# A change to a kernel

A Trainium2 kernel in Tile for eight cores. Each change is traced through the code before it is run; then its result is given, and at the end why.

## The inputs

From the reference program:

~~~python
D_MODEL = 1024
BATCH = 1
SEQ = 256
DEPTH = 2
CHUNK = 64
D_MIX = D_MODEL
D_MLSTM = D_MIX // 2
N_MLSTM_HEADS = 4
DH_MLSTM = D_MLSTM // N_MLSTM_HEADS
D_LRU = D_MIX - D_MLSTM
N_LRU_BLOCKS = 8
DB_LRU = D_LRU // N_LRU_BLOCKS
CONV_WIDTH = 4
LRU_C = 8.0
D_FF = 2816
N_EXPERTS = 8
TOP_K = 2
N_DENSE = (DEPTH + 1) // 2
N_MOE = DEPTH // 2
EPS = 1e-6
SPLITS = (D_MLSTM, 2 * D_MLSTM, 3 * D_MLSTM, 4 * D_MLSTM,
          4 * D_MLSTM + N_MLSTM_HEADS, 4 * D_MLSTM + 2 * N_MLSTM_HEADS,
          4 * D_MLSTM + 2 * N_MLSTM_HEADS + D_LRU)
D_IN = 4 * D_MLSTM + 2 * N_MLSTM_HEADS + 2 * D_LRU
kernel_name = 'hybrid_mlstm_rglru_moe_trunk'
~~~

The reference program's inputs, by name, type and shape, before any split over the cores:

~~~text
x: bfloat16 [1, 256, 1024]
c: bfloat16 [1, 1024]
w_ada: bfloat16 [2, 1024, 6144]
b_ada: bfloat16 [2, 6144]
g_norm_mix: bfloat16 [2, 1024]
g_norm_ffn: bfloat16 [2, 1024]
w_in: bfloat16 [2, 1024, 3080]
w_conv_qk: bfloat16 [2, 4, 1024]
b_conv_qk: bfloat16 [2, 1024]
b_gates: bfloat16 [2, 8]
w_conv_lru: bfloat16 [2, 4, 512]
b_conv_lru: bfloat16 [2, 512]
w_lru_a: bfloat16 [2, 8, 64, 64]
b_lru_a: bfloat16 [2, 512]
w_lru_x: bfloat16 [2, 8, 64, 64]
b_lru_x: bfloat16 [2, 512]
lru_lambda: bfloat16 [2, 512]
g_mix_out: bfloat16 [2, 1024]
w_out: bfloat16 [2, 1024, 1024]
w_ff_gate: bfloat16 [1, 1024, 2816]
w_ff_up: bfloat16 [1, 1024, 2816]
w_ff_down: bfloat16 [1, 2816, 1024]
w_router: bfloat16 [1, 1024, 8]
b_router: bfloat16 [1, 8]
w_exp_gate: bfloat16 [1, 8, 1024, 2816]
w_exp_up: bfloat16 [1, 8, 1024, 2816]
w_exp_down: bfloat16 [1, 8, 2816, 1024]
g_final: bfloat16 [1024]
~~~

## The kernel

This version passes the check below. Parts that the changes do not touch are left out, as marked.

~~~python
import math
import concourse.bass as bass
from concourse import mybir
BF = mybir.dt.bfloat16
F32 = mybir.dt.float32
AF = mybir.ActivationFunctionType
OP = mybir.AluOpType
AX = mybir.AxisListType
GROUPS = [list(range(8))]
ALL = ("core_a", "core_b", "hbm")
D = 1024
T = 256
FF = 2816
FFS = 352
EPS = 1e-6
NEG = -1e30
CAP = 96
SET6 = "natural_log_exp_and_others"
SET18 = "silu_and_others"
SETE = "exp_and_others"
FT = [(0, 128), (128, 128), (256, 96)]
def input_shard_spec():
# ... lines 23 to 43 left out
def kernel(tc, ins, outs):
    nc = tc.nc
    out = outs[0][0]
    V, S, P, G, SP = nc.vector, nc.scalar, nc.tensor, nc.gpsimd, nc.sync
    nc.scalar.preload_act_table_set(SET18)
    sp_pid = SP.partition_id()
    v_pid = V.partition_id()
    a_pid = S.partition_id()
    g_pid = G.partition_id()
    a_h = S.snap(a_pid // 2)
    g_h = G.snap(g_pid // 2)
    sp_h = SP.snap(sp_pid // 2)
    v_h = V.snap(v_pid // 2)
    v_half = V.snap(v_pid % 2)
    from contextlib import ExitStack
    with ExitStack() as es:
        cst = es.enter_context(tc.sbuf_pool(name="cst", bufs=1))
        wk = es.enter_context(tc.sbuf_pool(name="wk", bufs=1))
        big = es.enter_context(tc.sbuf_pool(name="big", bufs=33))
        pp = es.enter_context(tc.psum_pool(name="pp", bufs=8))
        def ps(shape, dt=F32):
            return pp.tile(shape, dt, name="ps", tag="ps")
        ET = mybir.EngineType
        es.enter_context(tc.manual_schedule(engines={ET.PE, ET.Activation, ET.DVE, ET.SP, ET.Pool}))
        def w2(shape, dt, name, bufs=None):
            tag = {"tg": "ri", "tu": "g2", "me": "sge", "fm": "u", "fb": "gl", "ig": "row", "fg": "row", "th": "sge", "fa": "row", "Bc": "row", "cr": "row", "Mr": "row", "mt": "row", "hsel": "Wt", "act0": "qk0", "act1": "qk1", "act2": "zp0"}.get(name, name)
            return wk.tile(shape, dt, name=name, tag=tag, bufs=bufs or (4 if tag == "row" else 2 if tag in ("ri", "sge", "g2", "mact", "selt") else 1))
        ident_src = cst.tile([128, 128], BF, name="onesb")
        onesb = ident_src
        prowA = cst.tile([16, 128], BF, name="prowA")
        prowA2 = cst.tile([10, 128], BF, name="prowA2")
        V.memset(prowA[:], 0.0)
        prow = cst.tile([40, 128], BF, name="prow")
        V.memset(prow[:], 0.0)
        def ld(dst, src, eng=None):
            return (eng or SP).dma_start(out=dst, in_=src)
        def after(d, gate):
            tc.add_manual_dep(d.ins, gate.ins.name, mybir.DependencyInfo(mybir.DependencyClass.Sync, mybir.DependencyReason.DATA), reason="gate")
            return d
        xmsg0 = cst.tile([128, 286], BF, name="xmsg0")
        xin = cst.tile([128, 2, 128], BF, name="xin")
        prowC = cst.tile([8, 128], BF, name="prowC")
# ... lines 86 to 88 left out
        ld(prowA[14:16, :], ins["g_norm_ffn"][:, :], S)
        ld(prowA[0:2, :], ins["b_ada"].rearrange("l (c f) -> (l c) f", c=6)[0:2, bass.ds(a_pid * 128, 128)], S)
        adaA = big.tile([128, 2, 8, 128], BF, name="adaA", tag="s4k")
        for i, ch in enumerate((0, 1)):
            ld(adaA[:, i], ins["w_ada"][0][:, bass.ds(sp_pid * 128 + 1024 * ch, 128)].rearrange("(k p) f -> p k f", p=128))
        ld(xmsg0[:, 278:286], ins["w_router"][0], S)
        for l in range(2):
            ld(xmsg0[:, 262 + 8 * l:270 + 8 * l], ins["w_in"][l][bass.ds(sp_pid * 128, 128), 2048:2056])
        adaB, adaC = [], []
        def load_ada(lst, l, n, base, i0, i1):
            for i in range(i0, i1):
                t = big.tile([128, 8, 256], BF, name=f"ada{l}_{i}", tag="s4k")
                ld(t[:], ins["w_ada"][l][:, bass.ds(sp_pid * n + (base + 256 * i), 256)].rearrange("(k p) f -> p k f", p=128))
                lst.append(t)
        wins, wouts = [], []
        def alloc_layer_in(l):
            wa = big.tile([128, 8, 256], BF, name=f"wina{l}", tag="s4k")
            wb = big.tile([128, 8, 194], BF, name=f"winb{l}", tag="s4k")
            wk_ = cst.tile([128, 8, 128], BF, name=f"wink{l}")
            wins.append((wa, wb, wk_))
        def load_layer_in(l, part, gate=None):
            src = ins["w_in"][l].rearrange("(k p) f -> p k f", p=128)
            wa, wb, wk_ = wins[l]
            if part == 0:
                g = [ld(wb[:, :, 0:128], src[:, :, bass.ds(sp_h * 128 + 1024, 128)]),
                     ld(wb[:, :, 128:192], src[:, :, bass.ds(sp_pid * 64 + 1536, 64)])]
            else:
                g = [ld(wa[:, :, 0:64], src[:, :, bass.ds(sp_pid * 64 + 2056, 64)]),
                     ld(wa[:, :, 64:128], src[:, :, bass.ds(sp_pid * 64 + 2568, 64)]),
                     ld(wa[:, :, 128:256], src[:, :, bass.ds(sp_h * 128, 128)]),
                     ld(wk_[:], src[:, :, bass.ds(sp_h * 128 + 512, 128)])]
            if gate is not None:
                after(g[0], gate)
        def load_layer_out(l):
            wo = cst.tile([128, 8, 128], BF, name=f"wout{l}")
            ld(wo[0:64], ins["w_out"][l, 0:512, :].rearrange("(r i) f -> i r f", i=64))
            ld(wo[64:128], ins["w_out"][l, 512:1024, :].rearrange("(r i) f -> i r f", i=64))
            wouts.append(wo)
        bgr = cst.tile([1, 16], BF, name="bgr")
# ... lines 128 to 131 left out
        onesf = cst.tile([128, 128], F32, name="onesf")
        V.memset(onesf[:], 1.0)
        identf = cst.tile([128, 128], F32, name="identf")
        G.affine_select(out=identf[:], in_=onesf[:], pattern=[[-1, 128]], compare_op=OP.is_equal, fill=0.0, base=0, channel_multiplier=1)
        identb = cst.tile([128, 128], BF, name="identb")
        G.affine_select(out=identb[:], in_=onesb[:], pattern=[[-1, 128]], compare_op=OP.is_equal, fill=0.0, base=0, channel_multiplier=1)
        cq = ins["w_conv_qk"].rearrange("l j f -> (l j) f")
        wlru = cst.tile([64, 2, 128], BF, name="wlru")
        ghm = cst.tile([1, 2, 64], BF, name="ghm")
        brr = cst.tile([1, 8], BF, name="brr")
        gfr = cst.tile([1, 128], BF, name="gfr")
# ... lines 143 to 146 left out
        ld(prow[34:36, 0:64], ins["lru_lambda"][:, :], G)
        ld(prow[0:8, :], cq[:, bass.ds(g_h * 128, 128)], G)
        ld(prow[8:16, :], cq[:, bass.ds(g_h * 128 + 512, 128)], G)
        ld(prow[16:18, :], ins["b_conv_qk"][:, bass.ds(g_h * 128, 128)], G)
        ld(prow[18:20, :], ins["b_conv_qk"][:, bass.ds(g_h * 128 + 512, 128)], G)
        ld(prow[36:38, 64:128], ins["g_mix_out"][:, bass.ds(g_pid * 64 + 512, 64)], G)
        def late_loads():
            ld(wlru[:, :, 0:64], ins["w_lru_a"].rearrange("l b d e -> (b d) l e"))
            ld(wlru[:, :, 64:128], ins["w_lru_x"].rearrange("l b d e -> (b d) l e"))
            ld(ghm[:], ins["g_mix_out"][:, bass.ds(sp_pid * 64, 64)][None, :, :])
            ld(gfr[:], ins["g_final"][None, :])
            ld(brr[:], ins["b_router"][:, :])
            ld(prowA2[0:4, :], ins["b_ada"][0, bass.ds(sp_pid * 512 + 2048, 512)].rearrange("(k p) -> k p", p=128))
            ld(prowA2[4:10, :], ins["b_ada"][1, bass.ds(sp_pid * 768, 768)].rearrange("(k p) -> k p", p=128))
        wfg, wfu, wfd = [], [], []
        def load_gu(dst, nm, gate=None):
            for k0, k1 in ((0, 5), (5, 8)):
                t = big.tile([128, k1 - k0, FFS], BF, name=f"{nm}{k0}", tag="s4k")
                d = ld(t[:], ins[nm][0].rearrange("(k p) f -> p k f", p=128)[:, k0:k1])
                if gate is not None and k0 == 0:
                    after(d, gate)
                dst += [t[:, k - k0, :] for k in range(k0, k1)]
        def load_ffn_rest(gate):
            load_gu(wfu, "w_ff_up", gate)
            for i0, i1 in ((0, 2), (2, 3)):
                t = big.tile([128, i1 - i0, D], BF, name=f"wfd{i0}", tag="s4k")
                for i in range(i0, i1):
                    o, n = FT[i]
                    ld(t[0:n, i - i0, :], ins["w_ff_down"][0, o:o + n, :])
                    wfd.append(t[:, i - i0, :])
        weg, weu, wed = [], [], []
        nexp = [0]
        def load_exp(n, gate=None):
            first = gate is not None
            for _ in range(n):
                i = nexp[0]
                if i >= 33:
                    return
                nexp[0] += 1
                j, w = i // 3, i % 3
                if w < 2:
                    wt, nm = ((weg, "w_exp_gate"), (weu, "w_exp_up"))[w]
                    t = big.tile([128, 8, 256], BF, name=f"{nm}{j}", tag="s4k")
                    wt.append(t)
                    d = ld(t[:], ins[nm][0, 0, :, 256 * j:256 * j + 256].rearrange("(k p) f -> p k f", p=128))
                else:
                    t = big.tile([128, 2, D], BF, name=f"wed{j}", tag="s4k")
                    d = ld(t[:], ins["w_exp_down"][0, 0, 256 * j:256 * j + 256, :].rearrange("(a p) f -> p a f", p=128))
                    wed.append(t)
                if first:
                    after(d, gate)
                    first = False
        upb = cst.tile([128, 128], BF, name="upb")
        G.affine_select(out=upb[:], in_=onesb[:], pattern=[[1, 128]], compare_op=OP.is_gt, fill=0.0, base=0, channel_multiplier=-1)
        maskp = cst.tile([128, 128], BF, name="maskp")
        V.memset(maskp[:], 0.0)
        G.affine_select(out=maskp[:], in_=maskp[:], pattern=[[1, 128]], compare_op=OP.is_ge, fill=-NEG, base=0, channel_multiplier=-1)
        zer = cst.tile([128, 1], F32, name="zer")
        V.memset(zer[:], 0.0)
        upf = cst.tile([128, 128], F32, name="upf")
        G.affine_select(out=upf[:], in_=onesf[:], pattern=[[1, 128]], compare_op=OP.is_ge, fill=0.0, base=0, channel_multiplier=-1)
        iota = cst.tile([128, CAP], F32, name="iota")
        G.iota(iota[:], pattern=[[1, CAP]], base=0, channel_multiplier=0, allow_small_or_imprecise_dtypes=True)
        qtr = cst.tile([128, 1], F32, name="qtr")
        V.memset(qtr[:], 0.25)
        epst = cst.tile([128, 1], F32, name="epst")
        V.memset(epst[:], EPS)
        bgc = cst.tile([1, 2, 194], BF, name="bgc")
# ... lines 215 to 217 left out
        condb = cst.tile([128, 8], BF, name="condb")
        S.activation(condb[:], pt[:, 0:8], AF.Silu)
        S.preload_act_table_set(SET6)
        parA = cst.tile([128, 16], F32, name="parA")
        def warm(n):
            pd = ps([128, T])
            for _ in range(n):
                P.matmul(pd[:, 0:T], lhsT=onesb[:], rhs=identf[:].bitcast(BF), start=True, stop=True)
        def allgather(dst, src, pat="R p f -> S p R f"):
            dst, src = (ap if ap.dtype == F32 else ap.bitcast(F32) for ap in (dst, src))
            with tc.collective(replica_groups=GROUPS, shared_outs=[dst], sems=1) as cc:
                n = cc.remote_dma_broadcast_einops(dst, src, remote_sem=cc.sems[0], repeat=pat)
                cc.wait_inc(cc.sems[0], n, acquire=[dst])
        def alltoall(dst, src, pat="R p S f -> S p R f"):
            with tc.collective(replica_groups=GROUPS, shared_outs=[dst], sems=1) as cc:
                n = cc.remote_dma_broadcast_einops(dst, src, remote_sem=cc.sems[0], rearrange=pat)
                cc.wait_inc(cc.sems[0], n, acquire=[dst])
        warm(8)
        own = cst.tile([128, 12], F32, name="own")
        def gemv(cols, pm):
            for i, w in enumerate(cols):
                for k in range(8):
                    P.matmul(pm[:, i:i + 1], lhsT=w[:, k, :], rhs=condb[:, k:k + 1], start=(k == 0), stop=(k == 7))
        mod0 = cst.tile([128, 48], F32, name="mod0")
        mod1 = cst.tile([128, 48], F32, name="mod1")
        def pick(l, c0, c1):
            m = (mod0, mod1)[l]
            V.tensor_copy(own[:, 6 * l + c0:6 * l + c1], m[:, 8 * c0:8 * c1].rearrange("p (c j) -> p c j", j=8)[:, :, bass.ds(v_pid, 1)].rearrange("p c j -> p (c j)"))
        Gs = cst.tile([128, 4], F32, name="Gs")
        def mkG(l, f):
            V.scalar_tensor_tensor(Gs[:, 2 * l + f:2 * l + f + 1], own[:, 6 * l + 3 * f + 1:6 * l + 3 * f + 2], 1.0, parA[:, 12 + 2 * f + l:13 + 2 * f + l], op0=OP.add, op1=OP.mult)
        m2 = cst.tile([128, 6], F32, name="m2")
        for l in range(2):
            V.tensor_copy(bgc[:, l, 192:193], bgr[:, bass.ds(v_h + 8 * l, 1)])
            V.tensor_copy(bgc[:, l, 193:194], bgr[:, bass.ds(v_h + (8 * l + 4), 1)])
        xT = cst.tile([128, T], F32, name="xT")
        px = ps([128, 2, 128], BF)
        for a in range(2):
            P.transpose(px[:, a, :], xin[:, a, :], identb[:])
        V.tensor_copy(xT[:], px[:].rearrange("p a t -> p (a t)"))
        sq0 = w2([128, T], BF, "sq")
        S.activation(sq0[:], xT[:], AF.Square)
        pt = ps([128, 32], BF)
        P.transpose(pt[:, 0:16], prowA[0:16, :], identb[0:16, 0:16])
        V.tensor_copy(parA[:], pt[:, 0:16])
        warm(2)
        pmA = ps([128, 2])
        gemv([adaA[:, 0], adaA[:, 1]], pmA)
        V.tensor_tensor(own[:, 0:2], pmA[:, 0:2], parA[:, 0:2], op=OP.add)
        mkG(0, 0)
        def send_x(gi):
            w = (286, 274, 262)[gi]
            msg = xmsg0 if gi == 0 else w2([128, w], BF, "xmsg")
            if gi:
                sq = w2([128, T], BF, "sq")
                S.activation(sq[:], xT[:], AF.Square)
            else:
                sq = sq0
            V.tensor_scalar(msg[:, 0:256], xT[:], Gs[:, gi:gi + 1], None, op0=OP.mult)
            pq = ps([128, 2])
            for a in range(2):
                P.matmul(pq[:, a:a + 1], lhsT=sq[:, 128 * a:128 * a + 128], rhs=onesb[:, 0:1], start=True, stop=True)
            c = (0, 3, 6)[gi]
            V.tensor_copy(msg[:, 256:258], own[:, c:c + 1].to_broadcast([128, 2]))
            if gi == 1:
                V.tensor_copy(msg[:, 262:274].bitcast(F32), m2[:, 0:6])
            last = V.tensor_copy(msg[:, 258:262].bitcast(F32), pq[:, 0:2])
            ev = wk.tile([128, 8, w], BF, name="xev", tag="ev", bufs=2)
            allgather(ev[:], msg[:])
            return ev, last
        ev, sent = send_x(0)
        load_layer_in(0, 1, sent)
        late_loads()
        pt = ps([128, 40], BF)
        P.transpose(pt[:, 0:40], prow[:, :], identb[0:40, 0:40])
        par = cst.tile([128, 40], F32, name="par")
        V.tensor_copy(par[:], pt[:, 0:40])
        sp_t = cst.tile([64, 2], F32, name="sp_t")
        S.activation(sp_t[:], par[0:64, 34:36], AF.Abs)
        S.activation(sp_t[:], sp_t[:], AF.Exp, scale=-1.0)
        S.activation(sp_t[:], sp_t[:], AF.Ln, bias=1.0)
        mxl = cst.tile([64, 2], F32, name="mxl")
        V.tensor_scalar(mxl[:], par[0:64, 34:36], -1.0, 0.0, op0=OP.mult, op1=OP.max)
        cs8 = cst.tile([64, 2], F32, name="cs8")
        V.tensor_tensor(cs8[:], mxl[:], sp_t[:], op=OP.add)
        V.tensor_scalar(cs8[:], cs8[:], -4.0, None, op0=OP.mult)
        nbl = cst.tile([128, 2], F32, name="nbl")
        V.tensor_scalar(nbl[:], par[:, 30:32], 0.5, None, op0=OP.mult)
        hgl = cst.tile([128, 2], F32, name="hgl")
        V.tensor_scalar(hgl[64:128, :], par[64:128, 36:38], 0.5, None, op0=OP.mult)
        wsum = cst.tile([128, 6], F32, name="wsum")
        V.tensor_reduce(wsum[:, 0:4], par[:, 0:16].rearrange("p (g j) -> p g j", j=4), axis=AX.X, op=OP.add)
        V.tensor_reduce(wsum[0:64, 4:6], par[0:64, 20:28].rearrange("p (g j) -> p g j", j=4), axis=AX.X, op=OP.add)
        def diags(l, E):
            dg = cst.tile([128, 2, 4, 128], BF, name="dg")
            dgl = cst.tile([64, 4, 64], BF, name="dgl")
            for j in range(4):
                c = 20 + 4 * l + j
                E.tensor_scalar(dgl[:, j, :], identb[0:64, 0:64], par[0:64, c:c + 1], None, op0=OP.mult)
            for gi in range(2):
                for j in range(4):
                    c = 8 * gi + 4 * l + j
                    E.tensor_scalar(dg[:, gi, j, :], identb[:], par[:, c:c + 1], None, op0=OP.mult)
            return dg, dgl
        ghb = cst.tile([128, 2, 64], F32, name="ghb")
        gfb = cst.tile([128, 128], F32, name="gfb")
        def late_rows():
            pg = ps([128, 128])
            P.matmul(pg[:, 0:128], lhsT=onesb[0:1, :], rhs=ghm[:].rearrange("p l f -> p (l f)"), start=True, stop=True)
            V.tensor_scalar(ghb[:].rearrange("p l f -> p (l f)"), pg[:, 0:128], 0.5, None, op0=OP.mult)
        def late_rows2():
            pg = ps([128, 128])
            P.matmul(pg[:, 0:128], lhsT=onesb[0:1, :], rhs=gfr[:], start=True, stop=True)
            V.tensor_copy(gfb[:], pg[:, 0:128])
        def pick_gates(ev, l):
            wb = wins[l][1]
            V.tensor_copy(wb[:, :, 192:193], ev[:, :, bass.ds(v_h + (262 + 8 * l), 1)])
            V.tensor_copy(wb[:, :, 193:194], ev[:, :, bass.ds(v_h + (266 + 8 * l), 1)])
        def rstd_ln(parts, n, name):
            ss = w2([128, 2], F32, name + "ss")
            g = V.tensor_reduce(ss[:], parts.rearrange("p r a -> p a r"), axis=AX.X, op=OP.add)
            lnv = w2([128, 2], F32, name + "ln")
            S.activation(lnv[:], ss[:], AF.Ln, scale=1.0 / n, bias=epst[:])
            return lnv, g
        def rstd_exp(lnv, name):
            rs = w2([128, 2], F32, name + "rs")
            S.activation(rs[:], lnv[:], AF.Exp, scale=-0.5)
            return rs
        def bcast_rows(col):
            pb = ps([128, T])
            for a in range(2):
                P.matmul(pb[:, 128 * a:128 * a + 128], lhsT=col[:, a:a + 1].to_broadcast([128, 128]), rhs=identf[:], start=True, stop=True)
            return pb
        def vo_shift(l, lhs):
            pr = ps([128, 194])
            for k in range(8):
                P.matmul(pr[:, 0:194], lhsT=lhs(k).to_broadcast([128, 128]), rhs=wins[l][1][:, k, :], start=(k == 0), stop=False)
            P.matmul(pr[:, 0:194], lhsT=onesb[0:1, :], rhs=bgc[:, l, :], start=False, stop=True)
            shv = w2([128, 194], F32, "shv")
            S.activation(shv[:], pr[:, 0:194], AF.Copy)
            return shv
        def mixer(l, ev, dgs, first=False, shv=None):
# ... lines 360 to 364 left out
            NT = T + 1
            pvo = []
            def z_vo(a):
                p = ps([128, 194])
                for k in range(8):
                    P.matmul(p[:, 0:194], lhsT=ev[:, k, 128 * a:128 * a + 128], rhs=wb[:, k, :], start=(k == 0), stop=(k == 7))
                pvo.append(p)
# ... lines 372 to 400 left out
            V.tensor_tensor(gl[64:128, :], px[64:128, 0:T], rb[64:128, :], op=OP.mult)
            V.scalar_tensor_tensor(cb[0:64, 2:3], sc[0:64, 2:3], wsum[0:64, 4 + l:5 + l], par[0:64, 28 + l:29 + l], op0=OP.mult, op1=OP.add)
            pz, zps, pcvs, ths, qk = [], [], [], [], []
            def z_qk(gi):
                pq = ps([128, NT])
                for k in range(8):
                    P.matmul(pq[:, 0:NT], lhsT=(wk_[:, k, :] if gi else wa[:, k, 128:256]), rhs=ev[:, k, 0:NT], start=(k == 0), stop=(k == 7))
                pz.append(pq)
            def zp_qk(gi):
                V.tensor_copy(sc[:, gi:gi + 1], pz[gi][:, T:NT])
                zp = w2([128, 3 + T], BF, f"zp{gi}")
                V.tensor_tensor(zp[:, 3:3 + T], pz[gi][:, 0:T], rb[:], op=OP.mult)
                V.tensor_scalar(zp[:, 0:3], sc[:, gi:gi + 1].to_broadcast([128, 3]), -1.0, None, op0=OP.mult)
                V.scalar_tensor_tensor(cb[:, gi:gi + 1], sc[:, gi:gi + 1], wsum[:, 2 * gi + l:2 * gi + l + 1], par[:, 16 + 2 * gi + l:17 + 2 * gi + l], op0=OP.mult, op1=OP.add)
                V.tensor_scalar(cbh[:, gi:gi + 1], cb[:, gi:gi + 1], 0.5, None, op0=OP.mult)
                zps.append(zp)
            def conv_qk(gi):
                pcv = ps([128, T])
                for j in range(4):
                    P.matmul(pcv[:, 0:T], lhsT=dg[:, gi, j, :], rhs=zps[gi][:, j:j + T], start=(j == 0), stop=(j == 3))
                th = w2([128, T], F32, "th")
                S.activation(th[:], pcv[:, 0:T], AF.Tanh, scale=0.5, bias=cbh[:, gi:gi + 1])
                S.activation(th[:], th[:], AF.Identity, bias=1.0)
                pcvs.append(pcv)
                ths.append(th)
            def silu_qk(gi):
                qt = w2([128, T], BF, f"qk{gi}")
                V.scalar_tensor_tensor(qt[:], pcvs[gi][:, 0:T], cb[:, gi:gi + 1], ths[gi][:], op0=OP.add, op1=OP.mult)
                qk.append(qt)
            z_qk(0)
            pcl = ps([64, T])
            for j in range(4):
                P.matmul(pcl[:, 0:T], lhsT=dgl[:, j, :], rhs=zl[:, j:j + T], start=(j == 0), stop=(j == 3))
            xcb = w2([64, T], BF, "xcb")
            S.activation(xcb[:], pcl[:, 0:T], AF.Identity, bias=cb[0:64, 2:3])
            glb = w2([128, T], F32, "glb")
            G.tensor_scalar(glb[64:128, :], gl[64:128, :], sc[64:128, 2:3], None, op0=OP.add)
            kk = math.sqrt(2.0 / math.pi)
            g2 = w2([128, T], F32, "g2")
            S.activation(g2[64:128, :], gl[64:128, :], AF.Square, bias=sc[64:128, 2:3])
            G.tensor_scalar(g2[64:128, :], g2[64:128, :], 0.044715 * kk, kk, op0=OP.mult, op1=OP.add)
            G.tensor_tensor(g2[64:128, :], g2[64:128, :], glb[64:128, :], op=OP.mult)
            so = w2([128, 2, 64], F32, "so")
            zp_qk(0)
            pB = ps([128, 2])
            P.matmul(pB[:, 0:1], lhsT=upf[:], rhs=lf[:, 0:1], start=True, stop=True)
            P.matmul(pB[:, 1:2], lhsT=upf[:], rhs=lf[:, 1:2], start=True, stop=False)
            P.matmul(pB[:, 1:2], lhsT=onesf[:], rhs=lf[:, 0:1], start=False, stop=True)
            cc = w2([128, 2], F32, "cc")
            V.tensor_tensor(cc[:], gif[:, 0, :], pB[:, 0:2], op=OP.subtract)
            cc_ = w2([128, 2], F32, "cc_")
            V.tensor_scalar(cc_[:], cc[:], -0.5 * math.log(128.0) - math.log(4.0), None, op0=OP.add)
            z_qk(1)
            for a in range(2):
                V.scalar_tensor_tensor(so[:, a, :], pvo[a][:, 128:192], rs[:, a:a + 1], shv[:, 128:192], op0=OP.mult, op1=OP.add)
            v1 = w2([128, 2, 129], BF, "v1")
            V.memset(v1[:, :, 128:129], 1.0)
            for a in range(2):
                V.scalar_tensor_tensor(v1[:, a, 0:128], pvo[a][:, 0:128], rs[:, a:a + 1], shv[:, 0:128], op0=OP.mult, op1=OP.add)
            S.activation(so[:], so[:], AF.Tanh, scale=0.5)
            pC = bcast_rows(cc)
            pri = ps([128, T])
            P.matmul(pri[:, 0:T], lhsT=wlru[:, l, :], rhs=xcb[:], start=True, stop=True)
            ri = w2([128, T], F32, "ri")
            S.activation(ri[:], pri[:, 0:T], AF.Tanh, scale=0.5, bias=nbl[:, l:l + 1])
            aa = w2([64, T], F32, "aa")
            S.activation(aa[:], ri[0:64, :], AF.Exp, scale=cs8[:, l:l + 1], bias=cs8[:, l:l + 1])
            a2 = w2([64, T], F32, "a2")
            G.tensor_scalar(a2[:], aa[:], 0.9999999, None, op0=OP.min)
            G.tensor_tensor(a2[:], a2[:], aa[:], op=OP.mult)
            zp_qk(1)
            Mr = w2([128, T], F32, "Mrep")
            V.tensor_tensor_scan(Mr[:], pC[:, 0:T], zer[:].to_broadcast([128, T]), 0.0, op0=OP.max, op1=OP.max)
            Wa = w2([128, 2, 128], F32, "Wa")
            V.tensor_tensor(Wa[:], Mr[:].rearrange("p (a t) -> p a t", a=2), maskp[:, None, :].to_broadcast([128, 2, 128]), op=OP.add)
            S.activation(g2[64:128, :], g2[64:128, :], AF.Tanh)
            conv_qk(0)
            silu_qk(0)
            xc = w2([64, T], F32, "xc")
            S.activation(xc[:], pcl[:, 0:T], AF.Identity, bias=cb[0:64, 2:3])
            G.tensor_scalar(g2[64:128, :], g2[64:128, :], 1.0, None, op0=OP.add)
            G.tensor_tensor(g2[64:128, :], g2[64:128, :], glb[64:128, :], op=OP.mult)
            pcol = ps([128, 2])
            for a in range(2):
                P.matmul(pcol[:, a:a + 1], lhsT=Mr[0:1, 128 * a:128 * a + 128], rhs=onesf[0:1, 0:1], start=True, stop=True)
            conv_qk(1)
            emn = w2([128, 2], F32, "emn")
            V.tensor_scalar(emn[:], pcol[:, 0:2], -40.0, None, op0=OP.max)
            silu_qk(1)
            qT, kT = qk
            pS = ps([128, 384])
            P.matmul(pS[:, 0:256], lhsT=kT[:, 0:128], rhs=qT[:, 0:256], start=True, stop=True)
            P.matmul(pS[:, 256:384], lhsT=kT[:, 128:256], rhs=qT[:, 128:256], start=True, stop=True)
            if first:
                late_rows()
            Wt = w2([128, 384], F32, "Wt")
            S.activation(Wt[:, 0:128], Wa[:, 0, :], AF.Exp, scale=-1.0, bias=cc_[:, 0:1])
            S.activation(Wt[:, 128:256], Mr[:, 128:256], AF.Exp, scale=-1.0, bias=cc_[:, 0:1])
            S.activation(Wt[:, 256:384], Wa[:, 1, :], AF.Exp, scale=-1.0, bias=cc_[:, 1:2])
            S.activation(emn[:], emn[:], AF.Exp, scale=-1.0)
            S.preload_act_table_set(SET6)
            Pt = w2([128, 384], BF, "Pt")
            V.tensor_tensor(Pt[:], pS[:, 0:384], Wt[:], op=OP.mult)
            S.activation(a2[:], a2[:], AF.Ln, scale=-0.25, bias=qtr[0:64, :])
            S.activation(a2[:], a2[:], AF.Exp, scale=0.5)
            pv = ps([128, 2, 129])
            P.matmul(pv[:, 0, :], lhsT=Pt[:, 0:128], rhs=v1[:, 0, :], start=True, stop=True)
            P.matmul(pv[:, 1, :], lhsT=Pt[:, 128:256], rhs=v1[:, 0, :], start=True, stop=False)
            P.matmul(pv[:, 1, :], lhsT=Pt[:, 256:384], rhs=v1[:, 1, :], start=False, stop=True)
            if first:
                pm2 = rest_gemv(0)
            else:
                warm(10)
            ssm = w2([128, 2], F32, "ssm")
            junk = w2([128, 128], F32, "junk")
            for a in range(2):
                S.activation(junk[:], pv[:, a, 0:128], AF.Square, accum_out=ssm[:, a:a + 1])
            u = w2([64, T], F32, "u")
            V.scalar_tensor_tensor(u[:], ri[64:128, :], 1.0, xc[:], op0=OP.add, op1=OP.mult)
            V.tensor_tensor(u[:], u[:], a2[:], op=OP.mult)
            dn = w2([128, 2], F32, "dn")
            V.tensor_tensor(dn[:], pv[:, :, 128], emn[:], op=OP.max)
            hs = w2([64, T], F32, "hs")
            V.tensor_tensor_scan(hs[:], aa[:], u[:], 0.0, op0=OP.mult, op1=OP.add)
            V.scalar_tensor_tensor(dn[:], pv[:, :, 128], -1.0, dn[:], op0=OP.mult, op1=OP.max)
            V.scalar_tensor_tensor(so[:], so[:], 1.0, ghb[:, l, None, :].to_broadcast([128, 2, 64]), op0=OP.add, op1=OP.mult)
            V.scalar_tensor_tensor(dn[:], dn[:], 128.0 * EPS, dn[:], op0=OP.mult, op1=OP.mult)
            V.scalar_tensor_tensor(ssm[:], dn[:], 1e-36, ssm[:], op0=OP.max, op1=OP.add)
            S.activation(ssm[:], ssm[:], AF.Ln, scale=1.0 / 128)
            S.activation(ssm[:], ssm[:], AF.Exp, scale=-0.5)
            V.scalar_tensor_tensor(g2[64:128, :], g2[64:128, :], 0.5, hs[:], op0=OP.mult, op1=OP.mult)
            sl = w2([128, T], BF, "sl")
            S.activation(sl[64:128, :], g2[64:128, :], AF.Square)
            msg = w2([128, 268], BF, "mmsg")
            hm = w2([128, 2, 64], BF, "hm")
            for a in range(2):
                V.scalar_tensor_tensor(hm[:, a, :], pv[:, a, bass.ds(v_half * 64, 64)], ssm[:, a:a + 1], so[:, a, :], op0=OP.mult, op1=OP.mult)
            pt_ = ps([64, 2, 128], BF)
            for a in range(2):
# ... lines 540 to 547 left out
            last = V.tensor_copy(msg[:, 256:260].bitcast(F32), pq[:, 0:2])
            return msg, last
        def finish_mixer(l, msg, mid):
            w = 268 if l == 0 else 260
            ev = wk.tile([128, 8, w], BF, name="mev", tag="ev", bufs=2)
            allgather(ev[:], msg[:, 0:w])
# ... lines 554 to 561 left out
            pm, pl = ps([128, T]), ps([128, T])
            for r in range(8):
                P.matmul(pm[:, 0:T], lhsT=wo[0:64, r, :], rhs=ev[0:64, r, 0:256], start=(r == 0), stop=(r == 7))
                P.matmul(pl[:, 0:T], lhsT=wo[64:128, r, :], rhs=ev[64:128, r, 0:256], start=(r == 0), stop=(r == 7))
                if r == 5:
                    pb = bcast_rows(rs)
            fb = w2([128, T], F32, "fb")
            S.activation(fb[:], pb[:, 0:T], AF.Copy, scale=own[:, 6 * l + 2:6 * l + 3])
            V.scalar_tensor_tensor(xT[:], pm[:, 0:T], own[:, 6 * l + 2:6 * l + 3], xT[:], op0=OP.mult, op1=OP.add)
            t = w2([128, T], F32, "fm")
            V.tensor_tensor(t[:], pl[:, 0:T], fb[:], op=OP.mult)
            V.tensor_tensor(xT[:], xT[:], t[:], op=OP.add)
            return gate
        dgs = diags(0, G)
        warm(14)
        load_ada(adaB, 0, 512, 2048, 0, 2)
        load_layer_out(0)
        load_ada(adaC, 1, 768, 0, 0, 3)
        load_gu(wfg, "w_ff_gate")
        parA2 = cst.tile([128, 10], F32, name="parA2")
        def rest_gemv(part):
            if part == 0:
                pt = ps([128, 10], BF)
                P.transpose(pt[:, 0:10], prowA2[:, :], identb[0:10, 0:10])
                V.tensor_copy(parA2[:], pt[:, 0:10])
            pm = ps([128, 6])
            gemv([t[:, :, 128 * i:128 * i + 128] for t in (adaC if part else adaB) for i in range(2)], pm)
            return pm
        msg, sent = mixer(0, ev, dgs, first=True)
        load_ffn_rest(sent)
        def mid0():
            alloc_layer_in(1)
            pick_gates(ev, 1)
            late_rows2()
            pm = rest_gemv(1)
            V.tensor_tensor(m2[:], pm[:, 0:6], parA2[:, 4:10], op=OP.add)
            warm(4)
        finish_mixer(0, msg, mid0)
        ev, sent = send_x(1)
        load_layer_in(1, 0, sent)
        load_layer_in(1, 1)
        load_layer_out(1)
        load_exp(2)
        dgs = diags(1, V)
        warm(11)
        lnv, gate = rstd_ln(ev[:, :, 258:262].bitcast(F32), D, "nrm")
        act = []
        rb = w2([128, T], F32, "rb")
        bff = cst.tile([128, 6], F32, name="bff")
        NT = T + 1
        for i, (o, n) in enumerate(FT):
            pgu = []
            for gi, wt in enumerate((wfg, wfu)):
                pg = ps([128, NT])
                pgu.append(pg)
                for k in range(8):
                    P.matmul(pg[0:n, 0:NT], lhsT=wt[k][:, o:o + n], rhs=ev[:, k, 0:NT], start=(k == 0), stop=(k == 7))
                if i == 0 and gi == 0:
                    pb = bcast_rows(lnv)
                    S.activation(rb[:], pb[:, 0:T], AF.Exp, scale=-0.5)
                    S.preload_act_table_set(SET18)
            tg = w2([128, T], F32, "tg")
            V.tensor_tensor(tg[0:n], pgu[0][0:n, 0:T], rb[0:n], op=OP.mult)
            V.tensor_copy(bff[0:n, 2 * i:2 * i + 1], pgu[0][0:n, T:NT])
            e = w2([128, T], F32, "sge")
            S.activation(e[0:n], tg[0:n], AF.Silu, bias=bff[0:n, 2 * i:2 * i + 1])
            tu = w2([128, T], F32, "tu")
            V.tensor_tensor(tu[0:n], pgu[1][0:n, 0:T], rb[0:n], op=OP.mult)
            V.tensor_copy(bff[0:n, 2 * i + 1:2 * i + 2], pgu[1][0:n, T:NT])
            at = w2([128, T], BF, f"act{i}", bufs=1)
            V.scalar_tensor_tensor(at[0:n], tu[0:n], bff[0:n, 2 * i + 1:2 * i + 2], e[0:n], op0=OP.add, op1=OP.mult)
            act.append(at)
        fmsg = cst.tile([128, 8, T], BF, name="fmsg", tag="am")
        pds = {}
        def down(c, i):
            o, n = FT[i]
            if i == 0:
                pds[c] = ps([128, T])
            P.matmul(pds[c][:, 0:T], lhsT=wfd[i][0:n, 128 * c:128 * c + 128], rhs=act[i][0:n, :], start=(i == 0), stop=(i == 2))
        for c in range(4):
            for i in range(2):
                down(c, i)
        for c in range(8):
            for i in range(2 if c < 4 else 0, 3):
                down(c, i)
            if c % 2:
                sent = S.activation(fmsg[:, c, :], pds[c][:, 0:T], AF.Copy)
            else:
                V.tensor_copy(fmsg[:, c, :], pds[c][:, 0:T])
        fev = cst.tile([128, 8, T], BF, name="fev", tag="ae")
        alltoall(fev[:], fmsg[:])
        load_exp(2, sent)
        S.preload_act_table_set(SET6)
        V.tensor_copy(mod1[:].rearrange("p (r m) -> p r m", r=8), ev[:, :, 262:274].bitcast(F32))
# ... lines 656 to 658 left out
        shb = cst.tile([128, 8], BF, name="shb")
        V.tensor_copy(shb[:], mod1[:, 0:8])
        shv1 = vo_shift(1, lambda k: shb[:, k:k + 1])
        warm(9)
        psum_f = ps([128, T])
        for r in range(8):
            P.matmul(psum_f[:, 0:T], lhsT=identb[:], rhs=fev[:, r, :], start=(r == 0), stop=(r == 7))
        V.scalar_tensor_tensor(xT[:], psum_f[:, 0:T], own[:, 5:6], xT[:], op0=OP.mult, op1=OP.add)
        ev, sent = send_x(2)
        load_exp(8, sent)
        warm(11)
        msg, sent = mixer(1, ev, dgs, shv=shv1)
        load_exp(2, sent)
        finish_mixer(1, msg, lambda: warm(11))
        em = cst.tile([128, 308], BF, name="em")
        xg = wk.tile([128, T], F32, name="xg", tag="gl")
# ... lines 675 to 677 left out
        wrf = cst.tile([128, 8], F32, name="wrf")
# ... lines 679 to 689 left out
        eev = wk.tile([128, 8, 308], BF, name="eev", tag="ev", bufs=2)
        allgather(eev[:], em[:])
        load_exp(33, sent)
        xtok = wk.tile([128, 2, 128], F32, name="xtok", tag="xc")
# ... lines 694 to 697 left out
        gtr = cst.tile([128, 128], F32, name="gtr")
# ... lines 699 to 701 left out
        brb = cst.tile([128, 8], F32, name="brb")
        V.tensor_copy(brb[:], pl[:, 128:136])
        warm(20)
        lgb = cst.tile([128, 8], F32, name="lgb")
        V.tensor_copy(gtr[:], pl[:, 0:128])
        st = eev[:, :, 256:308].bitcast(F32)
        red = cst.tile([128, 26], F32, name="red")
        V.tensor_reduce(red[:], st.rearrange("p r c -> p c r"), axis=AX.X, op=OP.add)
        rs2 = cst.tile([128, 2], F32, name="rs2")
# ... lines 711 to 713 left out
        lg = cst.tile([128, 2, 8], F32, name="lg")
        mx = cst.tile([128, 2, 8], F32, name="mx")
# ... lines 716 to 720 left out
        maskb2 = cst.tile([128, 2], BF, name="maskb2")
        V.tensor_tensor(maskb2[:], own_l, mx[:, :, 1], op=OP.is_ge)
        mask = cst.tile([128, 2], F32, name="mask")
        V.tensor_tensor(mask[:], own_l, mx[:, :, 1], op=OP.is_ge)
        mrs = cst.tile([128, 2], F32, name="mrs")
        V.tensor_tensor(mrs[:], mask[:], rs2[:], op=OP.mult)
        gd = cst.tile([128, 2, 2], F32, name="gd")
# ... lines 728 to 739 left out
        pos = cst.tile([128, 2], F32, name="pos")
        V.tensor_copy(pos[:], ppos[:, 0:2])
        cnt = cst.tile([1, 1], mybir.dt.int32, name="cnt")
        gate = cst.tile([128, 2], F32, name="gate")
        ymsg = cst.tile([128, 8, 2, 128], BF, name="ymsg", tag="am")
# ... lines 745 to 771 left out
            def down(j, at):
                for m in range(2):
                    for n in range(2):
                        P.matmul(py[n][:, 0:512], lhsT=at[:, m, :], rhs=wed[j][:, m, 512 * n:512 * n + 512], start=(j == 0 and m == 0), stop=(j == 10 and m == 1))
# ... lines 776 to 815 left out
        yev = cst.tile([128, 8, 256], BF, name="yev", tag="ae")
# ... lines 817 to 820 left out
        xf = wk.tile([128, 2, 128], F32, name="xf", tag="u")
# ... lines 822 to 824 left out
        om = cst.tile([128, 260], BF, name="om")
        ssf = cst.tile([128, 2], F32, name="ssf")
# ... lines 827 to 831 left out
        oev = wk.tile([128, 8, 260], BF, name="oev", tag="ev", bufs=2)
# ... lines 833 to 835 left out
        osb = cst.tile([128, 2, D], BF, name="osb", tag="am")
# ... lines 837 to 842 left out
~~~

## The check

Each version is built for the chip and then run in the instruction-level simulator with its race detector on. The run must end, and the outputs must be finite and agree with the reference within bounds. A version can fail by a data race, a semaphore race, a deadlock, NaN or inf, wrong values, a read of memory that it has not written, or a refusal by the build. The simulator fills memory that was never written with NaN and refuses most reads of bytes that still belong to an earlier tile. Tile gives a tile its slot at its first write; tiles of one tag take their slots in the order in which the code first writes them, while other ready work may be reordered; a deadlock over slots is found when the kernel is built. The race detector takes semaphore waits and drains, with what follows from them, as order. Queue order serves between TensorE's matmuls and transposes, except in the row-tile case below; on another engine it does not order a compute instruction's write after an earlier compute instruction's read, whatever the distance. It also counts as data races, when nothing orders them, two engines on one PSUM bank and 32-partition quadrant, reads included; two matmuls from different row tiles of one tiling mode into one bank and quadrant; and two Pool instructions in which different Q7 cores both read or both write the same 16 partitions, the cores being counted from each operand's start partition. A wait on an engine's compute instruction covers its earlier compute instructions. Most reads of SBUF or PSUM bytes last written under another tensor's name are refused, padding included.

## Change 1, to the kernel above

~~~diff
--- before.py
+++ after.py
@@ -67,7 +67,7 @@
         es.enter_context(tc.manual_schedule(engines={ET.PE, ET.Activation, ET.DVE, ET.SP, ET.Pool}))
         def w2(shape, dt, name, bufs=None):
             tag = {"tg": "ri", "tu": "g2", "me": "sge", "fm": "u", "fb": "gl", "ig": "row", "fg": "row", "th": "sge", "fa": "row", "Bc": "row", "cr": "row", "Mr": "row", "mt": "row", "hsel": "Wt", "act0": "qk0", "act1": "qk1", "act2": "zp0"}.get(name, name)
-            return wk.tile(shape, dt, name=name, tag=tag, bufs=bufs or (4 if tag == "row" else 2 if tag in ("ri", "sge", "g2", "mact", "selt") else 1))
+            return wk.tile(shape, dt, name=name, tag=tag, bufs=bufs or (4 if tag == "row" else 2 if tag in ("qx", "ri", "sge", "g2", "mact", "selt") else 1))
         ident_src = cst.tile([128, 128], BF, name="onesb")
         onesb = ident_src
         prowA = cst.tile([16, 128], BF, name="prowA")
@@ -150,14 +150,6 @@
         ld(prow[16:18, :], ins["b_conv_qk"][:, bass.ds(g_h * 128, 128)], G)
         ld(prow[18:20, :], ins["b_conv_qk"][:, bass.ds(g_h * 128 + 512, 128)], G)
         ld(prow[36:38, 64:128], ins["g_mix_out"][:, bass.ds(g_pid * 64 + 512, 64)], G)
-        def late_loads():
-            ld(wlru[:, :, 0:64], ins["w_lru_a"].rearrange("l b d e -> (b d) l e"))
-            ld(wlru[:, :, 64:128], ins["w_lru_x"].rearrange("l b d e -> (b d) l e"))
-            ld(ghm[:], ins["g_mix_out"][:, bass.ds(sp_pid * 64, 64)][None, :, :])
-            ld(gfr[:], ins["g_final"][None, :])
-            ld(brr[:], ins["b_router"][:, :])
-            ld(prowA2[0:4, :], ins["b_ada"][0, bass.ds(sp_pid * 512 + 2048, 512)].rearrange("(k p) -> k p", p=128))
-            ld(prowA2[4:10, :], ins["b_ada"][1, bass.ds(sp_pid * 768, 768)].rearrange("(k p) -> k p", p=128))
         wfg, wfu, wfd = [], [], []
         def load_gu(dst, nm, gate=None):
             for k0, k1 in ((0, 5), (5, 8)):
@@ -247,9 +239,6 @@
         def mkG(l, f):
             V.scalar_tensor_tensor(Gs[:, 2 * l + f:2 * l + f + 1], own[:, 6 * l + 3 * f + 1:6 * l + 3 * f + 2], 1.0, parA[:, 12 + 2 * f + l:13 + 2 * f + l], op0=OP.add, op1=OP.mult)
         m2 = cst.tile([128, 6], F32, name="m2")
-        for l in range(2):
-            V.tensor_copy(bgc[:, l, 192:193], bgr[:, bass.ds(v_h + 8 * l, 1)])
-            V.tensor_copy(bgc[:, l, 193:194], bgr[:, bass.ds(v_h + (8 * l + 4), 1)])
         xT = cst.tile([128, T], F32, name="xT")
         px = ps([128, 2, 128], BF)
         for a in range(2):
@@ -287,7 +276,6 @@
             return ev, last
         ev, sent = send_x(0)
         load_layer_in(0, 1, sent)
-        late_loads()
         pt = ps([128, 40], BF)
         P.transpose(pt[:, 0:40], prow[:, :], identb[0:40, 0:40])
         par = cst.tile([128, 40], F32, name="par")
@@ -329,6 +317,9 @@
             pg = ps([128, 128])
             P.matmul(pg[:, 0:128], lhsT=onesb[0:1, :], rhs=gfr[:], start=True, stop=True)
             V.tensor_copy(gfb[:], pg[:, 0:128])
+        for l in range(2):
+            V.tensor_copy(bgc[:, l, 192:193], bgr[:, bass.ds(v_h + 8 * l, 1)])
+            V.tensor_copy(bgc[:, l, 193:194], bgr[:, bass.ds(v_h + (8 * l + 4), 1)])
         def pick_gates(ev, l):
             wb = wins[l][1]
             V.tensor_copy(wb[:, :, 192:193], ev[:, :, bass.ds(v_h + (262 + 8 * l), 1)])
@@ -420,12 +411,13 @@
                     P.matmul(pcv[:, 0:T], lhsT=dg[:, gi, j, :], rhs=zps[gi][:, j:j + T], start=(j == 0), stop=(j == 3))
                 th = w2([128, T], F32, "th")
                 S.activation(th[:], pcv[:, 0:T], AF.Tanh, scale=0.5, bias=cbh[:, gi:gi + 1])
-                S.activation(th[:], th[:], AF.Identity, bias=1.0)
-                pcvs.append(pcv)
+                qx = w2([128, T], F32, "qx")
+                V.tensor_scalar(qx[:], pcv[:, 0:T], cb[:, gi:gi + 1], None, op0=OP.add)
+                pcvs.append(qx)
                 ths.append(th)
             def silu_qk(gi):
                 qt = w2([128, T], BF, f"qk{gi}")
-                V.scalar_tensor_tensor(qt[:], pcvs[gi][:, 0:T], cb[:, gi:gi + 1], ths[gi][:], op0=OP.add, op1=OP.mult)
+                V.scalar_tensor_tensor(qt[:], ths[gi][:], 1.0, pcvs[gi][:], op0=OP.add, op1=OP.mult)
                 qk.append(qt)
             z_qk(0)
             pcl = ps([64, T])
@@ -442,51 +434,49 @@
             G.tensor_tensor(g2[64:128, :], g2[64:128, :], glb[64:128, :], op=OP.mult)
             so = w2([128, 2, 64], F32, "so")
             zp_qk(0)
+            xc = w2([64, T], F32, "xc")
+            S.activation(xc[:], pcl[:, 0:T], AF.Identity, bias=cb[0:64, 2:3])
+            z_qk(1)
             pB = ps([128, 2])
-            P.matmul(pB[:, 0:1], lhsT=upf[:], rhs=lf[:, 0:1], start=True, stop=True)
-            P.matmul(pB[:, 1:2], lhsT=upf[:], rhs=lf[:, 1:2], start=True, stop=False)
+            P.matmul(pB[:, 0:2], lhsT=upf[:], rhs=lf[:, 0:2], start=True, stop=False)
             P.matmul(pB[:, 1:2], lhsT=onesf[:], rhs=lf[:, 0:1], start=False, stop=True)
+            for a in range(2):
+                V.scalar_tensor_tensor(so[:, a, :], pvo[a][:, 128:192], rs[:, a:a + 1], shv[:, 128:192], op0=OP.mult, op1=OP.add)
+            v1 = w2([128, 2, 129], BF, "v1")
+            V.memset(v1[:, :, 128:129], 1.0)
+            for a in range(2):
+                V.scalar_tensor_tensor(v1[:, a, 0:128], pvo[a][:, 0:128], rs[:, a:a + 1], shv[:, 0:128], op0=OP.mult, op1=OP.add)
+            S.activation(so[:], so[:], AF.Tanh, scale=0.5)
+            zp_qk(1)
             cc = w2([128, 2], F32, "cc")
             V.tensor_tensor(cc[:], gif[:, 0, :], pB[:, 0:2], op=OP.subtract)
             cc_ = w2([128, 2], F32, "cc_")
             V.tensor_scalar(cc_[:], cc[:], -0.5 * math.log(128.0) - math.log(4.0), None, op0=OP.add)
-            z_qk(1)
-            for a in range(2):
-                V.scalar_tensor_tensor(so[:, a, :], pvo[a][:, 128:192], rs[:, a:a + 1], shv[:, 128:192], op0=OP.mult, op1=OP.add)
-            v1 = w2([128, 2, 129], BF, "v1")
-            V.memset(v1[:, :, 128:129], 1.0)
-            for a in range(2):
-                V.scalar_tensor_tensor(v1[:, a, 0:128], pvo[a][:, 0:128], rs[:, a:a + 1], shv[:, 0:128], op0=OP.mult, op1=OP.add)
-            S.activation(so[:], so[:], AF.Tanh, scale=0.5)
-            pC = bcast_rows(cc)
             pri = ps([128, T])
             P.matmul(pri[:, 0:T], lhsT=wlru[:, l, :], rhs=xcb[:], start=True, stop=True)
             ri = w2([128, T], F32, "ri")
             S.activation(ri[:], pri[:, 0:T], AF.Tanh, scale=0.5, bias=nbl[:, l:l + 1])
+            conv_qk(0)
+            pC = bcast_rows(cc)
+            silu_qk(0)
             aa = w2([64, T], F32, "aa")
             S.activation(aa[:], ri[0:64, :], AF.Exp, scale=cs8[:, l:l + 1], bias=cs8[:, l:l + 1])
             a2 = w2([64, T], F32, "a2")
             G.tensor_scalar(a2[:], aa[:], 0.9999999, None, op0=OP.min)
             G.tensor_tensor(a2[:], a2[:], aa[:], op=OP.mult)
-            zp_qk(1)
             Mr = w2([128, T], F32, "Mrep")
             V.tensor_tensor_scan(Mr[:], pC[:, 0:T], zer[:].to_broadcast([128, T]), 0.0, op0=OP.max, op1=OP.max)
+            conv_qk(1)
             Wa = w2([128, 2, 128], F32, "Wa")
             V.tensor_tensor(Wa[:], Mr[:].rearrange("p (a t) -> p a t", a=2), maskp[:, None, :].to_broadcast([128, 2, 128]), op=OP.add)
-            S.activation(g2[64:128, :], g2[64:128, :], AF.Tanh)
-            conv_qk(0)
-            silu_qk(0)
-            xc = w2([64, T], F32, "xc")
-            S.activation(xc[:], pcl[:, 0:T], AF.Identity, bias=cb[0:64, 2:3])
-            G.tensor_scalar(g2[64:128, :], g2[64:128, :], 1.0, None, op0=OP.add)
-            G.tensor_tensor(g2[64:128, :], g2[64:128, :], glb[64:128, :], op=OP.mult)
+            silu_qk(1)
+            u = w2([64, T], F32, "u")
+            V.scalar_tensor_tensor(u[:], ri[64:128, :], 1.0, xc[:], op0=OP.add, op1=OP.mult)
             pcol = ps([128, 2])
             for a in range(2):
                 P.matmul(pcol[:, a:a + 1], lhsT=Mr[0:1, 128 * a:128 * a + 128], rhs=onesf[0:1, 0:1], start=True, stop=True)
-            conv_qk(1)
             emn = w2([128, 2], F32, "emn")
             V.tensor_scalar(emn[:], pcol[:, 0:2], -40.0, None, op0=OP.max)
-            silu_qk(1)
             qT, kT = qk
             pS = ps([128, 384])
             P.matmul(pS[:, 0:256], lhsT=kT[:, 0:128], rhs=qT[:, 0:256], start=True, stop=True)
@@ -498,6 +488,9 @@
             S.activation(Wt[:, 128:256], Mr[:, 128:256], AF.Exp, scale=-1.0, bias=cc_[:, 0:1])
             S.activation(Wt[:, 256:384], Wa[:, 1, :], AF.Exp, scale=-1.0, bias=cc_[:, 1:2])
             S.activation(emn[:], emn[:], AF.Exp, scale=-1.0)
+            S.activation(g2[64:128, :], g2[64:128, :], AF.Tanh)
+            G.tensor_scalar(g2[64:128, :], g2[64:128, :], 1.0, None, op0=OP.add)
+            G.tensor_tensor(g2[64:128, :], g2[64:128, :], glb[64:128, :], op=OP.mult)
             S.preload_act_table_set(SET6)
             Pt = w2([128, 384], BF, "Pt")
             V.tensor_tensor(Pt[:], pS[:, 0:384], Wt[:], op=OP.mult)
@@ -514,9 +507,7 @@
             ssm = w2([128, 2], F32, "ssm")
             junk = w2([128, 128], F32, "junk")
             for a in range(2):
-                S.activation(junk[:], pv[:, a, 0:128], AF.Square, accum_out=ssm[:, a:a + 1])
-            u = w2([64, T], F32, "u")
-            V.scalar_tensor_tensor(u[:], ri[64:128, :], 1.0, xc[:], op0=OP.add, op1=OP.mult)
+                V.scalar_tensor_tensor(junk[:], pv[:, a, 0:128], 1.0, pv[:, a, 0:128], op0=OP.mult, op1=OP.mult, accum_out=ssm[:, a:a + 1])
             V.tensor_tensor(u[:], u[:], a2[:], op=OP.mult)
             dn = w2([128, 2], F32, "dn")
             V.tensor_tensor(dn[:], pv[:, :, 128], emn[:], op=OP.max)
@@ -565,6 +556,7 @@
                 P.matmul(pl[:, 0:T], lhsT=wo[64:128, r, :], rhs=ev[64:128, r, 0:256], start=(r == 0), stop=(r == 7))
                 if r == 5:
                     pb = bcast_rows(rs)
+            warm(8)
             fb = w2([128, T], F32, "fb")
             S.activation(fb[:], pb[:, 0:T], AF.Copy, scale=own[:, 6 * l + 2:6 * l + 3])
             V.scalar_tensor_tensor(xT[:], pm[:, 0:T], own[:, 6 * l + 2:6 * l + 3], xT[:], op0=OP.mult, op1=OP.add)
@@ -574,9 +566,18 @@
             return gate
         dgs = diags(0, G)
         warm(14)
-        load_ada(adaB, 0, 512, 2048, 0, 2)
+        load_ada(adaB, 0, 512, 2048, 0, 1)
+        ld(wlru[:, :, 0:64], ins["w_lru_a"].rearrange("l b d e -> (b d) l e"))
+        ld(wlru[:, :, 64:128], ins["w_lru_x"].rearrange("l b d e -> (b d) l e"))
+        load_ada(adaB, 0, 512, 2048, 1, 2)
+        ld(ghm[:], ins["g_mix_out"][:, bass.ds(sp_pid * 64, 64)][None, :, :])
+        ld(prowA2[0:4, :], ins["b_ada"][0, bass.ds(sp_pid * 512 + 2048, 512)].rearrange("(k p) -> k p", p=128))
         load_layer_out(0)
-        load_ada(adaC, 1, 768, 0, 0, 3)
+        ld(prowA2[4:10, :], ins["b_ada"][1, bass.ds(sp_pid * 768, 768)].rearrange("(k p) -> k p", p=128))
+        load_ada(adaC, 1, 768, 0, 0, 2)
+        ld(gfr[:], ins["g_final"][None, :])
+        load_ada(adaC, 1, 768, 0, 2, 3)
+        ld(brr[:], ins["b_router"][:, :])
         load_gu(wfg, "w_ff_gate")
         parA2 = cst.tile([128, 10], F32, name="parA2")
         def rest_gemv(part):
@@ -589,6 +590,7 @@
             return pm
         msg, sent = mixer(0, ev, dgs, first=True)
         load_ffn_rest(sent)
+        load_exp(1)
         def mid0():
             alloc_layer_in(1)
             pick_gates(ev, 1)
@@ -638,11 +640,11 @@
             if i == 0:
                 pds[c] = ps([128, T])
             P.matmul(pds[c][:, 0:T], lhsT=wfd[i][0:n, 128 * c:128 * c + 128], rhs=act[i][0:n, :], start=(i == 0), stop=(i == 2))
-        for c in range(4):
+        for c in range(6):
             for i in range(2):
                 down(c, i)
         for c in range(8):
-            for i in range(2 if c < 4 else 0, 3):
+            for i in range(2 if c < 6 else 0, 3):
                 down(c, i)
             if c % 2:
                 sent = S.activation(fmsg[:, c, :], pds[c][:, 0:T], AF.Copy)
~~~

### Trace

1. The diff, hunk by hunk:
- `w2`: tag "qx" gets 2 buffers.
- `late_loads` and its call are removed. The seven loads (`wlru` twice, `ghm`, `gfr`, `brr`, `prowA2` twice) are placed among the `load_ada`/`load_layer_out` calls after `diags(0, G)`.
- The four `bgc` copies move below `late_rows2`.
- `conv_qk`/`silu_qk`: the second Activation on `th` goes. V writes `qx = pcv + cb`, and `silu_qk` reads `ths` and `qx`.
- Mixer middle: `xc`, `z_qk(1)`, `pB`, `so`, `v1`, `zp_qk(1)`, `conv_qk`, `pC` and `u` are reordered; `pB` becomes two matmuls.
- The `g2` Tanh and two Pool operations move after the `emn` Exp.
- The `ssm` squares go from S to V, with `pv` as both tensors.
- `finish_mixer` gains `warm(8)`.
- `load_exp(1)` is added after `load_ffn_rest(sent)`.
- The first down loop goes from 4 to 6 columns.

2. Moved loads: does any reader precede its writer? `wlru` is read in `mixer(0)` at `lhsT=wlru[:, l, :]`; `ghm` in `late_rows()` inside that mixer; `prowA2` in `rest_gemv(0)`, also inside it; `gfr` in `late_rows2` from `mid0`; `brr` in the router lines, which are left out but come later. All seven loads are issued before `msg, sent = mixer(0, ...)`. The two `prowA2` loads cover rows 0:4 and 4:10, so all 10 transposed rows are written. Closed by that call's position.

3. `bgc` copies: the printed reader is `vo_shift`, `rhs=bgc[:, l, :]`, called for layer 1 after the FFN; the layer 0 call can only be inside the mixer's partly left-out head. Its definition follows the copies' new place, so the columns 192:194 are written first.

4. "qx": `[128, 256]` F32, 1024 bytes, two slots, so 2 KiB more per partition. The SBUF total cannot be formed from the printed lines. Each mixer writes two `qx` tiles; the first is consumed by `silu_qk(0)` before `conv_qk(1)` in program order, and layer 1's tiles come long after. `th` has tag "sge" with two slots and the same pattern. No slot cycle.

5. Does `pcv` now collide? S reads it at `AF.Tanh`, V at `V.tensor_scalar(qx[:], pcv...)`, with no data link between the two reads. Formerly V's read followed through `th`. They share a bank, but Tile serialises same-bank accesses of two engines inside one tensor, reads included, so an edge is made. The algebra is (th + 1)·(pcv + cb), equal to the old (pcv + cb)·(th + 1). Both inputs of the new `silu_qk` are SBUF, starting at partition 0.

6. `pB`: the first matmul writes columns 0:2 with `start=True`, clearing the bank's bits and setting those of columns 0 and 1. The second adds `onesf` times `lf[:, 0:1]` onto column 1 only. Column 0 = upf·lf0, column 1 = upf·lf1 + ones·lf0, as before. Column 0 never receives a `stop=True`; the Trainium skill's PSUM page says the last flag has no observable effect. What the check thinks of it is not printed. The value is right.

7. PSUM slots, 8 of one tag. In the mixer the printed live set at `pB` is two `pvo`, `pz[1]`, `pcl` (its last read, `xc`, is already issued) and `pB`, with `pz[0]` consumed by `zp_qk(0)`. Then `so`, `v1` and `zp_qk(1)` release before `pri`, the first `pcv` and `pC`. All releasers precede the next allocation in program order. In the FFN, six `pds` plus the last `pgu` pair make 8; `c = 6` allocates after columns 0 to 5 are finished and evacuated in turn. `warm(8)` makes `pm`, `pl`, `pb` and one more. No cycle.

8. `load_exp(1)`: "s4k" tiles before it are adaA 1, layer 0 weights 2, adaB 2, adaC 3, gate 2, up 2, down 2 = 14. The new tile is the 15th, then winb1 and wina1, then 32 more experts: 49 in all for 33 slots. Would the 48th tile need the slot of `weg[0]`, which lives into the MoE? Slots come from a free pool, and the 14 early tiles and the two layer 1 tiles are finished by `load_exp(33, sent)`: 16 free plus 33 live gives 49. The counts meet exactly. The counter gives 1, 3, 5, 13, 15, then 18 more to 33.

9. `xc` and `u` early: `xc` reads `pcl` on S, as `xcb` did. `u` reads `ri[64:128, :]` and `xc[:]`, inputs in different quadrants, as the removed line did; Tile adds the waits for later Vector instructions. `ri` is written by its Tanh, above. Slot "u" is shared with "fm", whose layer 0 tile has been read by then.

10. `g2`: Square, two Pool operations, then Tanh, +1 and times `glb`, all on 64:128; its reader `g2 * 0.5 * hs` is still later. All Pool operands start at 64, so each core meets its own partitions. Tanh stands before `S.preload_act_table_set(SET6)`, and Exp neighbours it. Sound.

11. The `ssm` line: `V.scalar_tensor_tensor(junk[:], pv[:, a, 0:128], 1.0, pv[:, a, 0:128], op0=OP.mult, op1=OP.mult, accum_out=ssm[:, a:a + 1])`. Where do the tensor inputs live? `pv = ps([128, 2, 129])` is a PSUM tile, so both in0 and in1 are PSUM. Is that legal for VectorE? The PSUM page states that a VectorE instruction may take at most one tensor input from PSUM; given two, the second is read as zeros with no error from the chip. The exceptions named are pointer scalars and the match pairs; neither covers this. Identical addresses are not an exception. Every other V line printed here has at most one PSUM tensor: `Pt` pairs `pS` with `Wt`, `dn` pairs `pv` with `emn`, `v1` pairs `pvo` with `shv`. The old line had one input on S.

12. Consequence if it is built: the product is pv·0, so `ssm` accumulates 0 for both `a`. Then `ssm` = max(dn·dn·128·EPS, 1e-36) + 0, and Exp(-0.5·Ln(ssm/128)) gives about 1/(|dn|·sqrt(EPS)), i.e. 1000/|dn| in place of the reciprocal RMS. `hm` would be far too large in both layers, finite but wrong. If the build applies the operand rule, it refuses before any run.

13. Weighing: the sole fault found is the two-PSUM operand pair in step 11, present in both mixer calls and on every schedule. The build meets it first, as an operand the hardware rules do not allow; failing that, wrong values follow from step 12. A simulator that reads both operands faithfully would let it pass, and the `pB` column without a `stop=True` of its own and 2 KiB of space remain small risks. The forecast is a refusal by the build, with wrong values second.

Verdict before the run: the build refuses it (chance of passing: 24 in 100).

### Result

The version was refused by the build.

~~~text
AssertionError: scalar_tensor_tensor: in0 and in1 cannot both be in PSUM; an instruction reads at most one non-scalar input from PSUM (copy one to SBUF first)
~~~

## Trying a fix

Step 11 found it: `scalar_tensor_tensor` gets the PSUM tile `pv` as both in0 and in1, and the message allows one non-scalar PSUM input. The squares need a single PSUM read; a one-input `AF.Square` with `accum_out` supplies that without an extra copy. No other printed Vector line pairs two.

~~~diff
--- before.py
+++ after.py
@@ -508,5 +508,5 @@
             junk = w2([128, 128], F32, "junk")
             for a in range(2):
-                V.scalar_tensor_tensor(junk[:], pv[:, a, 0:128], 1.0, pv[:, a, 0:128], op0=OP.mult, op1=OP.mult, accum_out=ssm[:, a:a + 1])
+                S.activation(junk[:], pv[:, a, 0:128], AF.Square, accum_out=ssm[:, a:a + 1])
             V.tensor_tensor(u[:], u[:], a2[:], op=OP.mult)
             dn = w2([128, 2], F32, "dn")
~~~

The patched line has one tensor input and is the form that passed before, so the refusal cannot recur there; the reordering, the `qx` tiles and the moved loads stay. It adds no tile. What the check had not yet judged remains: 2 KiB more SBUF, column 0 of `pB` without a `stop=True`, the exact count of 49 tiles on 33 slots, and the left-out lines. None shows a fault on the printed code, so a pass is more likely than not. Chance of passing: 74 in 100.

The patched version passed the check.

The pass confirms that the refused operand pair was the only fault the check finds; the patched version was not run on a chip. The patch cures the fault. It gives up one part of the change, the move of these squares to VectorE, and keeps the rest. `pv` is the only printed place that needed mending.

## Why change 1 failed

The rule is that a VectorE instruction may take at most one tensor input from PSUM. The Trainium skill's PSUM page gives it, and the builder applies it as the instruction is written, so no schedule or value matters. Naming the same slice twice gives no exemption. Before the change the ScalarE `AF.Square` took `pv` once and squared it inside the engine, so the limit did not arise.

On a chip. The build refuses this version, so no program exists and nothing reaches a chip.

The trace in hindsight. The forecast was right, and step 11 decided it: it traced `pv` to PSUM and found two tensor inputs there.

Step 5 holds. The count in step 8 holds too: with 14 early tiles, two layer 1 tiles and 33 experts the 49 stands, and it fits the 33 slots.

Steps 2 and 3 rested in part on left-out lines. The patched version keeps column 0 of `pB` without a `stop=True` of its own, the two `qx` slots, the six early `down` columns and `load_exp(1)`, so these doubts are settled for the check. Step 12, on the values that would follow if it were built, was never put to a run.

To carry over. When an elementwise operation is moved from ScalarE to VectorE and its one PSUM source becomes both tensor inputs, check where in0 and in1 live: at most one may be in PSUM, even if they are the same slice.
